# A change to a kernel

A Trainium2 kernel in raw Bass. Each change is traced through the code before it is run; then its result is given, and at the end why.

## The inputs

From the reference program:

~~~python
D_MODEL = 1024
BATCH = 1
SEQ = 1024
DEPTH = 2
CHUNK = 64
CONV_WIDTH = 512
CONV_GROUPS = 8
CONV_K = 3
RWKV_WIDTH = 512
RWKV_HEAD = 64
RWKV_HEADS = RWKV_WIDTH // RWKV_HEAD
D_DECAY_LORA = 64
D_AAA_LORA = 64
D_GATE_LORA = 128
A_COLS = 3 * CONV_WIDTH
RWKV_COLS = 3 * RWKV_WIDTH + D_DECAY_LORA + D_AAA_LORA + D_GATE_LORA
EVEN_IN_COLS = A_COLS + RWKV_COLS
EVEN_MIX_WIDTH = CONV_WIDTH + RWKV_WIDTH
N_HEADS = 16
N_KV_HEADS = 2
GROUP = N_HEADS // N_KV_HEADS
HEAD_DIM = 64
WINDOW = 128
WINDOW_CHUNKS = WINDOW // CHUNK
BAND = WINDOW_CHUNKS * CHUNK
QKV_COLS = (N_HEADS + 2 * N_KV_HEADS) * HEAD_DIM
D_FF = 4 * D_MODEL
EPS = 1e-6
LNX_EPS = 64e-5
NEG_INF = -1e30
N_EVEN = (DEPTH + 1) // 2
N_ODD = DEPTH // 2
kernel_name = "hybrid_conv_rwkv7_swa_sink_encoder"
_drawn_inputs = setup_inputs
def setup_inputs(seed: int = 0) -> dict:
    key = jax.random.key(seed)
    ks = jax.random.split(key, 32)
    nrm = lambda k, shape, scale: jax.random.normal(k, shape, jnp.float32) * scale
    d = D_MODEL
    return {
        "x": nrm(ks[0], (BATCH, SEQ, d), 1.0),
        "norm_mix": 1.0 + nrm(ks[1], (DEPTH, d), 0.02),
        "norm_mlp": 1.0 + nrm(ks[2], (DEPTH, d), 0.02),
        "mlp_up": nrm(ks[3], (DEPTH, d, D_FF), d ** -0.5),
        "mlp_down": nrm(ks[4], (DEPTH, D_FF, d), D_FF ** -0.5),
        "w_in_ab": nrm(ks[5], (N_EVEN, d, EVEN_IN_COLS), d ** -0.5),
        "conv_w": nrm(ks[6], (N_EVEN, CONV_K, CONV_WIDTH), CONV_K ** -0.5),
        "shift_mu": jax.random.uniform(ks[7], (N_EVEN, RWKV_COLS), jnp.float32),
        "w0": jax.random.uniform(ks[8], (N_EVEN, RWKV_WIDTH), jnp.float32, -3.0, 1.0),
        "w_decay2": nrm(ks[9], (N_EVEN, D_DECAY_LORA, RWKV_WIDTH), 0.5 * D_DECAY_LORA ** -0.5),
        "a0": nrm(ks[10], (N_EVEN, RWKV_WIDTH), 0.1),
        "w_aaa2": nrm(ks[11], (N_EVEN, D_AAA_LORA, RWKV_WIDTH), 0.5 * D_AAA_LORA ** -0.5),
        "w_gate2": nrm(ks[12], (N_EVEN, D_GATE_LORA, RWKV_WIDTH), D_GATE_LORA ** -0.5),
        "k_k": 0.85 + nrm(ks[13], (N_EVEN, RWKV_WIDTH), 0.05),
        "k_a": 1.0 + nrm(ks[14], (N_EVEN, RWKV_WIDTH), 0.05),
        "r_k": nrm(ks[15], (N_EVEN, RWKV_HEADS, RWKV_HEAD), 0.1),
        "lnx_w": 1.0 + nrm(ks[16], (N_EVEN, RWKV_WIDTH), 0.02),
        "lnx_b": nrm(ks[17], (N_EVEN, RWKV_WIDTH), 0.02),
        "w_out_ab": nrm(ks[18], (N_EVEN, EVEN_MIX_WIDTH, d), EVEN_MIX_WIDTH ** -0.5),
        "w_qkv": nrm(ks[19], (N_ODD, d, QKV_COLS), d ** -0.5),
        "q_gain": 1.0 + nrm(ks[20], (N_ODD, HEAD_DIM), 0.02),
        "k_gain": 1.0 + nrm(ks[21], (N_ODD, HEAD_DIM), 0.02),
        "sinks": nrm(ks[22], (N_ODD, N_HEADS), 0.5),
        "w_o": nrm(ks[23], (N_ODD, N_HEADS * HEAD_DIM, d), (N_HEADS * HEAD_DIM) ** -0.5),
    }
def setup_inputs(seed=0):
    import zlib
    import numpy as np
    out = dict(_drawn_inputs(seed))
    spreads = {}
    factors = {'w_decay2': 3.162,
     'a0': 3.376,
     'k_k': 8.0,
     'k_a': 3.184,
     'lnx_w': 8.0,
     'lnx_b': 8.0,
     'q_gain': 8.0,
     'k_gain': 8.0,
     'sinks': 4.662}
    for name, (base, spread) in spreads.items():
        noise = np.random.default_rng([zlib.crc32(name.encode()), seed]).standard_normal(out[name].shape)
        drawn = base * np.exp(spread * noise) if base else spread * noise
        out[name] = __import__('jax').numpy.asarray(drawn.astype(out[name].dtype))
    for name, factor in factors.items():
        out[name] = (out[name] * factor).astype(out[name].dtype)
    return out
~~~

## The kernel

This version passes the check below. Parts that the changes do not touch are left out, as marked.

~~~python
from contextlib import ExitStack
import numpy as np
import concourse.bass as bass
from concourse import mybir
from concourse.alu_op_type import AluOpType as ALU
ACT = mybir.ActivationFunctionType
AXX = mybir.AxisListType.X
F32 = mybir.dt.float32
F32R = mybir.dt.float32r
P = 128
D = 1024
S = 1024
KD = D // P
HALF = 512
NT = S // P
RH = 64
# ... lines 17 to 20 left out
LEVELS = 6
# ... lines 22 to 25 left out
C_ID, C_BLK, C_ONE, C_MU, C_MX, C_M0, C_RST, C_DIST = 0, 128, 256, 384, 640, 1408, 1536, 2048
C_END = C_DIST + 2 * WIN
# ... lines 28 to 31 left out
STAGE = {"in": (0, 0), "out": (26, 26), "mlp0": (34, 34), "qkv": (98, 130), "wo": (108, 140),
# ... lines 33 to 37 left out
def shape_constants():
# ... lines 39 to 46 left out
    for k in range(LEVELS):
        b = 2 << k
        c[:, C_MX + k * P:C_MX + (k + 1) * P] = (
# ... lines 50 to 59 left out
def hybrid_trunk(nc, x, norm_mix, norm_mlp, mlp_up, mlp_down, w_in_ab, conv_w, shift_mu, w0,
# ... lines 61 to 80 left out
    CON = at("constants", [C_END], 189)
# ... lines 82 to 97 left out
    AR = at("a_r_dec", [2, 4, 2, P], 32)
# ... lines 99 to 103 left out
    TOK = at("token_major", [4, 4 * P], 60)
    MTRB = at("mt_rb", [8, 2, P], 68)
    NTRK = at("nt_rk", [8, 2, P], 76)
# ... lines 107 to 111 left out
    XL = at("x_level", [8, P], 180)
    SS = at("state", [4, P], 184)
    SP_ = at("state_in", [4, P], 186)
    NV = at("nv_part", [4 * P], 104)
    UU = at("u_part", [4 * P], 106)
    T0, T1, T2, T3, T4 = (at(f"prep_t{n}", [4, P], 108 + 2 * n) for n in range(5))
# ... lines 118 to 131 left out
    with ExitStack() as ctx:
        PS = ctx.enter_context(nc.psum_tensor("ps", [P, 8, HALF], F32))
        def sem(name):
            return ctx.enter_context(nc.semaphore(name))
# ... lines 136 to 149 left out
        ident = CON[:, C_ID:C_ID + P]
        blk = CON[:, C_BLK:C_BLK + P]
        ones = CON[:, C_ONE:C_ONE + P]
        def vb(row, n=4, m=P):
            return VT[:, row:row + n].unsqueeze(2).to_broadcast([P, n, m])
        def over(ap, n):
            return ap.unsqueeze(1).to_broadcast([P, n, ap.shape[1]])
        def acc(a_slot, half=None):
            return (PS[:, 2 * a_slot:2 * a_slot + 2, :] if half is None
                    else PS[:, 2 * a_slot + half, :])
# ... lines 160 to 178 left out
        def load_stage(sp, name, src, units):
            u0, _ = STAGE[name]
# ... lines 181 to 183 left out
        def load_mlp(sp, l):
            u0, _ = STAGE[f"mlp{l}"]
# ... lines 186 to 219 left out
        acc_banks67 = PS[:, 6:8, :].rearrange("p b n -> p (b n)")
# ... lines 221 to 245 left out
        def norm_pool(pool, name):
            base = 13 * (NORMS[name] - 1)
            TT = nc.gpsimd.tensor_tensor
            for k in range(KD - 1):
# ... lines 250 to 252 left out
                TT((ST1 if k else ST2)[:, 0:S], X[:, k], X[:, k], ALU.mult).then_inc(sq_pool, 1)
                if k:
                    pool.wait_ge(sq_pool, base + 2 * k)
                    TT(ST2[:, 0:S], ST2[:, 0:S], ST1[:, 0:S], ALU.add).then_inc(sq_pool, 1)
        def norm_act(act, name, row):
            n, f = NORMS[name], H_FILL[name]
            act.wait_ge(acc_done, STAGE[name][1] + 2)
            for k in range(KD):
# ... lines 261 to 265 left out
                if k == 3:
                    act.wait_ge(ss_tok, n)
                    rms_root(act, PS[:, 4, 0:NT])
# ... lines 269 to 271 left out
        def rms_spread(act, n):
            act.wait_ge(rinv_tr, n + 1)
            nc.scalar.copy(RI[:, :], PS[:, 4:6, :].rearrange("p b n -> p (b n)")).then_inc(ri_done, 1)
# ... lines 275 to 290 left out
        def norm_between(t, name):
            n = NORMS[name]
            def sums():
                t.wait_ge(ss_add, n)
                for tile in range(NT):
                    m = nc.tensor.matmul(PS[:, 4, tile:tile + 1], ST2[:, tile * P:tile * P + P], ones[:, 0:1],
# ... lines 297 to 305 left out
        def bank(n):
            return PS[:, n, :].rearrange("p (a m) -> p a m", m=P)
# ... lines 308 to 385 left out
                    dve.wait_ge(acc_free[q], 3 * i + q + 3)
                    cu = ST2
                    nc.vector.tensor_tensor(cu[:, 2:S + 2], ST1[:, 0:S], WA[:, :], ALU.mult).then_inc(conv_step, 1)
                    dve.wait_ge(conv_step, 4 * g + 1)
                    dve.wait_ge(gl_free, g + 1)
                    nc.vector.tensor_scalar(GL[:, :], cu[:, 2:S + 2], w[2], None, ALU.mult).then_inc(conv_step, 1)
                    for n in (1, 0):
                        dve.wait_ge(conv_step, 4 * g + 3 - n)
                        nc.vector.scalar_tensor_tensor(GL[:, :], cu[:, n:S + n], w[n], GL[:, :], ALU.mult,
                                                       ALU.add).then_inc(conv_step, 1)
                    dve.wait_ge(conv_step, 4 * g + 4)
                    nc.vector.tensor_tensor(GL[:, :], GL[:, :], ST0[:, 0:S], ALU.mult).then_inc(conv_done, 1)
            dve.wait_ge(conv_done, 5)
            nc.vector.memset(ST0[:, 0:1], 0.0).then_inc(shift_zero, 1)
            nc.vector.memset(ST1[:, 0:1], 0.0).then_inc(shift_zero, 1)
            dve.wait_ge(shift_zero, 2)
            with dve.Fori(0, 6) as i:
                for j in range(2):
                    split_lo(dve, 1 - j, 12 + 2 * i + j + 1)
                    shift(dve, 2 * i + j, j, 6 + i, RKV[:, bass.ds(2 * i + j, 1), :])
            split_lo(dve, 1, 25)
            dve.wait_ge(gl_free, 5)
            shift(dve, 12, 0, 12, WA[:, :].unsqueeze(1))
            shift(dve, 13, 1, 12, GL[:, :].unsqueeze(1))
        def shift(dve, n, slot, half, dst):
            st = (ST0, ST1)[slot]
            dve.wait_ge(acc_done, 2 * half + slot + 3)
            dve.wait_ge(shift_done, n + 1)
            scale_out(dve, st[:, 1:S + 1], slot)
            dve.wait_ge(acc_free[slot], half + 2)
            nc.vector.tensor_tensor(dst, st[:, 0:S].unsqueeze(1), st[:, 1:S + 1].unsqueeze(1), ALU.subtract)\
                .then_inc(shift_diff, 1)
            dve.wait_ge(shift_diff, n + 1)
            mu = VT[:, bass.ds(V_MU + n, 1)]
            nc.vector.scalar_tensor_tensor(dst, dst, mu, st[:, 1:S + 1].unsqueeze(1), ALU.mult, ALU.add)\
                .then_inc(shift_done, 1)
        class Track:
            def __init__(self, name, steps):
                self.sem, self.steps, self.next = sem(name), steps, 0
            def done(self, instruction, step):
                assert self.steps[self.next] == step, (self.steps[self.next], step)
                self.next = (self.next + 1) % len(self.steps)
                instruction.then_inc(self.sem, 1)
# ... lines 429 to 439 stand in the diff
                            (("y", 0), ("y", 1), ("dt", 0), ("dtt", 0), ("dt", 1), ("dtt", 1))
                            if not (w == "dt" and k == LEVELS - 1)]
# ... lines 442 to 451 stand in the diff
        out_dve = Track("out_dve", ["d", "rcp", "m1", "m4", "yb"])
        out_pool = Track("out_pool", ["m2"])
        state_zero, ar_zero = sem("state_zero"), sem("a_r_pads_zero")
        def part(c, first):
            return RKV[:, first:first + 4, bass.ds(c * P, P)]
# ... lines 457 to 463 stand in the diff
        def is_first(c):
            return at_start(c, 1)
        def head_sums(ps, src):
            for p in range(NP_):
                m = nc.tensor.matmul(ps[:, 2 * p:2 * p + 2], src[:, p], blk[:, 0:P:RH], start=True, stop=True)
            return m
        def spread_back(ps, src):
            for p in range(NP_):
                m = nc.tensor.transpose(ps[:, p], src[:, p], ident)
            return m
        def by_head(ap, cols):
            return (ap.rearrange("p a (g m) -> p (a g) m", m=RH), cols.unsqueeze(2).to_broadcast([P, 2 * NP_, RH]))
        def prep_pool_step(pool, e, s, place):
            TT = nc.gpsimd.tensor_tensor
            if place == HEAD[0]:
                if not is_first(e):
                    prep_pe.wait(pool, e - 1, "za")
                    waited(pool, "pool")
                prep_pool.done(nc.gpsimd.tensor_copy(WAG[:, :], WA[:, bass.ds(e * P, P)]), "wag")
            if place == 0:
                prep_pool.done(nc.gpsimd.tensor_copy(VC[:, s], part(e, 8)), "vc")
            if place == 1:
# ... lines 486 to 496 stand in the diff
                prep_dve.wait(pool, e, "bon")
                prep_pool.done(TT(BON[:, s], BON[:, s], vb(V_LB), ALU.add), "lb")
        def prep_pe_step(t, e, s, place):
            if place == HEAD[0]:
                prep_pool.wait(t, e, "wag")
                for p in range(4):
                    m = nc.tensor.matmul(bank(7)[:, p], LOR[:, 0, p * P:(p + 1) * P], WAG[:, :],
                                         start=True, stop=True)
                prep_pe.done(m, "zw")
            if place == HEAD[1]:
                prep_dve.wait(t, e, "zws")
                for p in range(4):
                    m = nc.tensor.matmul(bank(7)[:, p], LOR[:, 1, p * P:(p + 1) * P], WAG[:, :],
                                         start=True, stop=True)
                prep_pe.done(m, "za")
            if place == 0:
                prep_dve.wait(t, e, "zas")
                if not is_first(e):
                    solve_act.wait(t, e - 1, "nv")
                prep_act.wait(t, e, "sq")
                prep_pe.done(head_sums(PS[:, 7], T6), "n2")
            if place == 2:
                prep_act.wait(t, e, "spread")
                prep_pe.done(spread_back(bank(7), T6), "nt")
            if place == 4:
                prep_dve.wait(t, e, "kkn")
                prep_pool.wait(t, e, "rk2")
                prep_pe.done(nc.tensor.matmul(bank(7), blk, T7[:, :], start=True, stop=True), "bon")
        def prep_act_step(act, e, s, place):
            A = nc.scalar.activation
            if place == HEAD[0]:
                prep_dve.wait(act, e, "kkr")
                prep_act.done(A(T6[:, :], T5[:, :], ACT.Square), "sq")
                prep_dve.wait(act, e, "zws")
                prep_act.done(A(T0[:, :], T0[:, :], ACT.Sigmoid), "sw")
            if place == HEAD[1]:
                prep_dve.wait(act, e, "zas")
                prep_act.done(A(T1[:, :], T1[:, :], ACT.Sigmoid), "a")
            if place == 0:
                prep_dve.wait(act, e, "dx")
                prep_act.done(A(GS[:, s], GSR[:, :], ACT.Exp, scale=-KAPPA), "g")
# ... lines 538 to 545 stand in the diff
                prep_dve.wait(act, e, "rcp")
                dst, src = by_head(T6[:, :], NR[:, :])
# ... lines 548 to 554 stand in the diff
                    rows = slice(RH * par, RH * par + RH)
                    prep_act.done(nc.scalar.copy(ARP[rows, :, par], AR[rows, s]), f"pad{par}")
        def prep_dve_step(dve, e, s, place):
            V, TT, STT = prep_dve, nc.vector.tensor_tensor, nc.vector.scalar_tensor_tensor
            k = part(e, 4)
            if place == HEAD[0]:
                if not is_first(e):
                    V.wait(dve, e - 1, "bon")
                V.done(TT(T5[:, :], k, vb(V_KK), ALU.mult), "kkr")
                prep_pe.wait(dve, e, "zw")
                V.done(TT(T0[:, :], bank(7), vb(V_W0), ALU.add), "zws")
            if place == HEAD[1]:
                prep_pe.wait(dve, e, "za")
                V.done(TT(T1[:, :], bank(7), vb(V_A0), ALU.add), "zas")
            if place == HEAD[2]:
                prep_act.wait(dve, e, "sw")
                flat = lambda ap: ap.rearrange("p a n -> p (a n)")
                V.done(nc.vector.tensor_tensor_scan(flat(T2[:, :]), CON[:, C_RST:C_RST + 4 * P], flat(T0[:, :]),
                                                    0.0, ALU.mult, ALU.add), "scan")
                V.wait(dve, e, "scan")
                V.done(nc.vector.tensor_copy(GSR[:, 0], T2[:, :, 63]), "mid")
                V.wait(dve, e, "mid")
                V.done(TT(GSR[:, 1], T2[:, :, 127], GSR[:, 0], ALU.subtract), "end")
# ... lines 578 to 606 stand in the diff
        def out_pe_step(t, o, place):
            if place == 0:
                solve_act.wait(t, o, "o")
                out_pe.done(nc.tensor.matmul(bank(6), blk, part(o, 4), start=True, stop=True), "mean")
            if place == 1:
# ... lines 612 to 618 stand in the diff
                out_dve.wait(t, o, "m1")
                for p in range(4):
                    m = nc.tensor.matmul(bank(6)[:, p], LOR[:, 2, p * P:(p + 1) * P], GL[:, bass.ds(o * P, P)],
                                         start=True, stop=True)
                out_pe.done(m, "gate")
        def out_act_step(act, o, place):
            if place == 0:
                out_dve.wait(act, o, "d")
                waited(act, "act")
                out_act.done(nc.scalar.activation(SQO, part(o, 4), ACT.Square), "sq")
            if place == 1:
                out_pe.wait(act, o, "var")
                out_act.done(nc.scalar.activation(VR[:, :], PS[:, 6, 0:2 * NP_], ACT.Sqrt, bias=VT[:, 91:92],
                                                  scale=1.0 / RH), "sd")
            if place == "root":
                out_dve.wait(act, o, "rcp")
                dst, src = by_head(SQO, VR[:, :])
                out_act.done(nc.scalar.copy(dst, src), "spread")
        def out_pool_step(pool, o, place):
            oo = part(o, 4)
            if place == 4:
                out_dve.wait(pool, o, "m1")
                waited(pool, "pool")
                out_pool.done(nc.gpsimd.tensor_tensor(oo, oo, vb(V_LW), ALU.mult), "m2")
# ... lines 643 to 662 stand in the diff
                O.done(TT(part(o, 0), oo, bank(6), ALU.mult), "yb")
        def chunk_pe(t, c, s, prep, outp):
            T, MM, TR = solve_pe, nc.tensor.matmul, nc.tensor.transpose
            prep_dve.wait(t, c, "bon")
            prep_pool.wait(t, c, "rk2")
            for q in range(4):
                for p in range(4):
                    src = (AR[:, s, p, 0], BK[:, s, 0, p], BK[:, s, 1, p], VC[:, s, p])[q]
                    m = TR(bank(q)[:, p], src, ident)
                T.done(m, f"tok{q}")
            if prep:
                prep_pe_step(t, c + 1, 1 - s, HEAD[0])
            prep_act.wait(t, c, "pad1")
            for q in two:
                for b in two:
                    if q == 0 and b == 0:
                        if not is_first(c):
                            solve_dve.wait(t, c - 1, "s1")
                    elif q == 0:
                        solve_act.wait(t, c, "tok3")
                    elif b == 0:
                        solve_act.wait(t, c, "tok1")
                    else:
                        solve_dve.wait(t, c, "m0")
                    for j in two:
                        m = MM(PS[:, PRODUCT_BANK[q, b] + j].rearrange("p (g a m) -> p g a m", g=2, m=P),
                               BK[:, s, q, 2 * b + j], ARP[:, 2 * b + j], start=True, stop=True)
                    T.done(m, f"p{q + 1}_{b}")
                if q == 0 and prep:
                    prep_pe_step(t, c + 1, 1 - s, HEAD[1])
            for b in two:
                solve_pool.wait(t, c, f"tt_{b}")
                solve_dve.wait(t, c, f"n{b}")
                for j in range(4):
                    m = TR(bank(3 * b)[:, j], TIT[:, 4 * b + j], ident)
                T.done(m, f"t0_{b}")
                if b == 0:
                    solve_dve.wait(t, c, "n1")
                    if prep:
                        prep_dve.wait(t, c + 1, "zas")
                    for h in range(8):
                        m = MM(PS[:, 7, RH * h:RH * h + RH], NTRK[:, h, 0], TOK[:, 3, RH * h:RH * h + RH],
# ... lines 705 to 716 stand in the diff
                        solve_dve.wait(t, c, f"t{k - 1}_{b}")
# ... lines 718 to 723 stand in the diff
                        solve_dve.wait(t, c, f"tt{k - 1}_{b}")
                    if k < LEVELS - 1:
                        for j in range(4):
                            m = MM(bank(3 * b + 1)[:, j], TIT[:, 4 * b + j], YL[:, 4 * b + j],
                                   start=True, stop=True)
                        T.done(m, f"dt{k}_{b}")
# ... lines 730 to 735 stand in the diff
                    lo = RH * (h % 2)
                    m = MM(PS[lo:lo + RH, 0, P * (h // 2):P * (h // 2) + P], TOK[:, 0, RH * h:RH * h + RH],
                           TIT[:, h], start=True, stop=True)
            T.done(m, "wt")
# ... lines 740 to 761 stand in the diff
                       skip_group_check=True)
            T.done(m, "s")
            for h in range(8):
                lo = RH * (h % 2)
                m = MM(PS[lo:lo + RH, 6, P * (h // 2):P * (h // 2) + P], UU[:, RH * h:RH * h + RH],
                       MTRB[:, h, 1], start=False, stop=True, skip_group_check=True)
            T.done(m, "o")
        def chunk_act(act, c, s, prep, outp):
            T = solve_act
            for q in range(4):
                solve_pe.wait(act, c, f"tok{q}")
                T.done(nc.scalar.copy(TOK[:, q], PS[:, q]), f"tok{q}")
            if prep:
                for place in HEAD:
                    prep_act_step(act, c + 1, 1 - s, place)
            solve_pe.wait(act, c, "t0_0")
            T.done(nc.scalar.copy(heads(TI, 0), bank(0)), "t0_0")
            solve_pe.wait(act, c, "nv")
            T.done(nc.scalar.copy(NV[:, :], PS[:, 7]), "nv")
            solve_pe.wait(act, c, "t0_1")
            T.done(nc.scalar.copy(heads(TI, 1), bank(3)), "t0_1")
            for k in range(LEVELS):
                for b in two:
                    solve_pe.wait(act, c, f"y{k}_{b}")
                    T.done(nc.scalar.copy(heads(YL, b), bank(3 * b)), f"y{k}_{b}")
                for place in (k, "root") if k == 1 else (k,):
                    if outp:
                        out_act_step(act, c - 1, place)
                    if prep:
                        prep_act_step(act, c + 1, 1 - s, place)
            solve_pe.wait(act, c, "wt")
            T.done(nc.scalar.copy(WT[:, :], bank(0)), "wt")
            solve_pe.wait(act, c, "z")
            T.done(nc.scalar.copy(ZZ[:, :], PS[:, 1]), "z")
            solve_pe.wait(act, c, "o")
            waited(act, "act")
            T.done(nc.scalar.copy(part(c, 4), bank(6)), "o")
        PRODUCT_BANK = {(0, 0): 4, (0, 1): 2, (1, 0): 0, (1, 1): 4}
        def chunk_dve(dve, c, s, prep, outp):
            T, TT = solve_dve, nc.vector.tensor_tensor
            if prep:
                prep_dve_step(dve, c + 1, 1 - s, HEAD[0])
            if not is_first(c):
                solve_pe.wait(dve, c - 1, "o")
            for q, dst in ((0, MTRB), (1, NTRK)):
                for b in two:
                    solve_pe.wait(dve, c, f"p{q + 1}_{b}")
                    T.done(TT(dst[:, 4 * b:4 * b + 4].rearrange("p h a m -> p h (a m)"),
                              PS[:, PRODUCT_BANK[q, b]:PRODUCT_BANK[q, b] + 2].rearrange(
                                  "p j (g m) -> p (j g) m", g=2),
# ... lines 812 to 817 stand in the diff
            if is_first(c):
                dve.wait_ge(state_zero, 1)
            else:
                T.wait(dve, c - 1, "s")
            T.done(TT(SP_[:, :], SS[:, :], G1M[:, s], ALU.mult), "s_in")
            for k in range(LEVELS):
                for b in two:
                    if k < LEVELS - 1:
                        solve_pe.wait(dve, c, f"dt{k}_{b}")
# ... lines 827 to 836 stand in the diff
            solve_pe.wait(dve, c, "s")
            T.done(TT(SS[:, :], bank(4), SP_[:, :], ALU.add), "s1")
            T.wait(dve, c, "s1")
            T.done(TT(SS[:, :], SS[:, :], GS[:, s, 1].unsqueeze(2).to_broadcast([P, 4, P]), ALU.mult), "s")
        def chunk_pool(pool, c, s, prep, outp):
            T, TT = solve_pool, nc.gpsimd.tensor_tensor
            if prep:
                prep_pool_step(pool, c + 1, 1 - s, HEAD[0])
            if not is_first(c):
                solve_pe.wait(pool, c - 1, "o")
            for b in two:
                solve_dve.wait(pool, c, f"m{b}")
                T.done(TT(heads(TIT, b), MTRB[:, 4 * b:4 * b + 4, 0], over(CON[:, C_M0:C_M0 + P], 4), ALU.mult),
                       f"i{b}")
# ... lines 851 to 859 stand in the diff
                    out_pool_step(pool, c - 1, k)
                if prep:
                    prep_pool_step(pool, c + 1, 1 - s, k)
            if prep:
                prep_pool_step(pool, c + 1, 1 - s, "end")
        def recurrence(engine, chunk, prep_step, out_step, before_last=None, beside_last=None):
            for place in PLACES:
                prep_step(engine, 0, 0, place)
            chunk(engine, 0, 0, True, False)
            with engine.Fori(0, (NT - 2) // 2) as i:
                for j in two:
                    chunk(engine, 2 * i + (1 + j), 1 - j, True, True)
            if before_last:
                before_last()
            chunk(engine, NT - 1, 1, False, True)
            for place in PLACES:
                out_step(engine, NT - 1, place)
# ... lines 877 to 883 stand in the diff
            if k == 0:
                act.wait_ge(ya_back, 16)
            if k == 4:
                out_dve.wait(act, NT - 1, "yb")
            nc.scalar.copy(Hh[:, k], mixed_source(k)).then_inc(h_hi, 1)
            if k == 0:
                split_hi(act, 0, 13, 28)
        def mixed_dve(dve, k):
            h_lo_split(dve, 1, k, mixed_source(k))
            if k == 0:
                split_lo(dve, 0, 26)
        def beside(step):
            return lambda place: [step(k) for k in SPLIT_AT.get(place, ())]
        qk_sq, qk_ms, qk_sd, qk_rc, qk_ex, qk_tr, qk_norm = (
            sem("qk_squared"), sem("qk_mean_square"), sem("qk_root"), sem("qk_inverted"), sem("qk_expanded"),
            sem("qk_inverse_transposed"), sem("qk_normed"))
        k2_in, v_tr, v_tok = sem("k2_in"), sem("v_transposed"), sem("v_token_major")
        SQB = (SQ[:, 0:S], ST2[:, 0:S])
        STB = (ST0[:, 0:S], ST1[:, 0:S])
        def qkv_pe(t):
            u0, a0_ = STAGE["qkv"]
            def unit(j, slot, half, between, ready=None):
                product(t, slot, slot, a0_ // 2 + half, u0 + j, 8, P, 0, Hh, Hl, ready=ready, between=between)
            def mean_square(n, slot):
                t.wait_ge(qk_sq, n + 1)
                for tile in range(NT):
                    m = nc.tensor.matmul(PS[:, 4, 2 * tile:2 * tile + 2], SQB[slot][:, tile * P:tile * P + P],
                                         blk[:, 0:P:RH], start=True, stop=True)
                m.then_inc(qk_ms, 1)
            def spread(n, slot):
                t.wait_ge(qk_ex, n + 1)
                t.wait_ge(qk_norm, n + 2)
                for tile in range(NT):
                    m = nc.tensor.transpose(bank(6 + tile // 4)[:, tile % 4], SQB[slot][:, tile * P:tile * P + P], ident)
                m.then_inc(qk_tr, 1)
            def norm_steps(n, slot):
                return {3: lambda: mean_square(n, slot), 6: lambda: spread(n, slot)}
            def v_transposes():
                t.wait_ge(acc_free[1], a0_ // 2 + 2)
                t.wait_ge(pads_zero, 3)
                t.wait_ge(qk_norm, 3)
                for n in range(9):
                    m = nc.tensor.transpose(bank((6, 7, 5)[n // 4])[:, n % 4], VP[:, P * n:P * n + P], ident)
                m.then_inc(v_tr, 1)
# ... lines 928 to 937 left out
        def qkv_act(act):
            u0, a0_ = STAGE["qkv"]
            def inverse_root(n, slot):
# ... lines 941 to 943 left out
                nc.scalar.activation(QR[:, :], PS[:, 4, 0:2 * NT], ACT.Sqrt, bias=VT[:, 90:91], scale=1.0 / RH)\
# ... lines 945 to 962 left out
        def qkv_dve(dve):
# ... lines 964 to 984 left out
            for kv in two:
# ... lines 986 to 1007 left out
        q_pool = Track("q_tile_copied", ["q"])
        v_pool = Track("v_tile_copied", ["v"])
        p_pool = Track("probs_pool", ["p1", "p3"])
        sc_pe = Track("score_pe", [f"sc{g}" for g in range(4)])
        pv_pe = Track("value_pe", [f"t{w}{g}" for g in range(4) for w in "ab"] + ["pv"])
        sc_dve = Track("score_dve", [f"{w}{g}" for g in range(4) for w in ("b", "max", "neg")] + ["sink"])
        pv_dve = Track("value_dve", ["den", "rcp", "p0", "e0", "e1", "p2", "e2", "e3"])
        sc_act = Track("score_act", [f"e{g}" for g in range(4)] + ["sink"])
        pv_act = Track("value_act", [f"e{g}" for g in range(4)] + ["o0", "o1"])
        ptb_zero, nsnk_ok = sem("probs_rest_zero"), sem("minus_sinks_ready")
        slopes = [2.0 ** (-8.0 * (h + 1) / NQ) for h in range(NQ)]
        def score_banks(g):
            return PS[:, 2 * (g % 2):2 * (g % 2) + 2, 0:2 * WIN]
# ... lines 1021 to 1030 left out
        def score_products(t, tile, s, g):
# ... lines 1032 to 1037 left out
            for j in two:
# ... lines 1039 to 1055 left out
        def value_products(t, tile, s):
# ... lines 1057 to 1063 left out
            for kv in range(NKV):
                for n, pt in enumerate((PTA, PTB)):
                    for par in two:
                        o = PS[RH * par:RH * par + RH, 6 + kv].rearrange("p (a m) -> p a m", m=P)
# ... lines 1068 to 1080 left out
        def round_dve(dve, new, old, s):
            o = 1 - s
            first = C_DIST + WIN if at_start(new, 1) else C_DIST
            dist = CON[:, first:first + WIN]
# ... lines 1085 to 1156 left out
        def attention(engine, one_round):
            one_round(engine, 0, None, 0)
            one_round(engine, 1, 0, 1)
            with engine.Fori(0, (NT - 4) // 2) as i:
                for j in two:
# ... lines 1162 to 1177 left out
        def x_banks(tile):
            return PS[:, 2 * (tile % 2):2 * (tile % 2) + 2, :].rearrange("p b (k n) -> p (b k) n", n=P)
        @block.sync
        def _(sp):
            sp.dma_start(CON[:, 0:C_MU], consts[:, 0:C_MU]).then_inc(const_in, 16)
# ... lines 1183 to 1195 left out
            for half in two:
# ... lines 1197 to 1203 left out
            sp.dma_start(CON[:, C_MU:C_DIST], consts[:, C_MU:C_DIST]).then_inc(late_in, 16)
# ... lines 1205 to 1209 left out
            with sp.Fori(0, 7) as i:
                for j in two:
                    load_unit(sp, j, 12 + 2 * i + j, win[:, :, bass.ds(i * 256 + (1536 + P * j), P)])
            solve_pe.wait(sp, NT - 1, "p2_1")
# ... lines 1214 to 1217 left out
            sp.dma_start(CON[:, C_DIST:], consts[:, C_DIST:]).then_inc(dist_in, 16)
            for j in two:
                load_unit(sp, j, u0 + j, wqkv[:, :, S + P * j:S + P * j + P])
            with sp.Fori(0, 4) as i:
                for j in two:
# ... lines 1223 to 1226 left out
            for j in two:
                sp.sem_inc(out_dma[j], 16)
            with sp.Fori(0, NT // 2) as i:
                for j in two:
# ... lines 1231 to 1233 left out
            for j in two:
                sp.wait_ge(out_dma[j], 16 * (NT // 2 + 1))
        @block.gpsimd
        def _(pool):
# ... lines 1238 to 1257 left out
            def ya_read():
                prep_pool.wait(pool, NT - 1, "vc")
# ... lines 1260 to 1268 left out
            for kv in two:
# ... lines 1270 to 1279 left out
        def _(act):
# ... lines 1281 to 1314 left out
            residual_done(act, "end")
            with act.Fori(0, NT // 2) as i:
                for j in two:
# ... lines 1318 to 1321 left out
        def _(t):
# ... lines 1323 to 1326 left out
            nc.tensor.transpose(PS[:, 7, 0:V_ROWS], VROW[0:V_ROWS, :], ident[0:V_ROWS, 0:V_ROWS]).then_inc(vec_t, 1)
# ... lines 1328 to 1336 left out
            with t.Fori(1, 13) as i:
                for j in two:
                    product(t, j, j, i, 2 * i + j, 8, P, 0, Hh, Hl)
            t.wait_ge(late_in, 16 * N_LATE)
            recurrence(t, chunk_pe, prep_pe_step, out_pe_step)
# ... lines 1342 to 1349 left out
            with t.Fori(0, NT // 2) as i:
                for j in two:
# ... lines 1352 to 1357 left out
        def _(dve):
            dve.sem_inc(w_lo, 2)
            for j in two:
# ... lines 1361 to 1368 left out
            nc.vector.tensor_copy(VT[:, 0:V_ROWS], PS[:, 7, 0:V_ROWS]).then_inc(vec_ok, 1)
# ... lines 1370 to 1389 left out
            recurrence(dve, chunk_dve, prep_dve_step, lambda e, o, place: out_dve_step(e, o, 1, place),
# ... lines 1391 to 1409 left out
            with dve.Fori(0, NT // 2) as i:
                for j in two:
                    dve.wait_ge(out_tr, 2 * i + j + 3)
                    dve.wait_ge(out_dma[j], 16 * i + 16)
                    for q in two:
# ... lines 1415 to 1432 left out
~~~

## The check

Each version is built for the chip and then run in the instruction-level simulator with its race detector on. The run must end, and the outputs must be finite and agree with the reference within bounds. A version can fail by a data race, a semaphore race, a deadlock, NaN or inf, wrong values, a read of memory that it has not written, or a refusal by the build. The simulator fills memory that was never written with NaN and refuses most reads of bytes that still belong to an earlier tile.

## Change 1, to the kernel above

~~~diff
--- before.py
+++ after.py
@@ -429,11 +429,11 @@
             def wait(self, engine, chunk, step):
                 engine.wait_ge(self.sem, len(self.steps) * chunk + (self.steps.index(step) + 1))
         two = (0, 1)
-        prep_pool = Track("prep_pool", ["wag", "vc", "g1m", "r_dec", "rk", "rk2", "lb"])
+        prep_pool = Track("prep_pool", ["wag", "vc", "g1m", "rk", "rk2", "lb"])
         prep_pe = Track("prep_pe", ["zw", "za", "n2", "nt", "bon"])
         prep_act = Track("prep_act", ["sq", "sw", "a", "g", "e1", "e2", "e1x", "nrm", "spread", "pad0", "pad1"])
         prep_dve = Track("prep_dve", ["kkr", "zws", "zas", "scan", "mid", "end", "d", "dx", "ka", "k2", "max", "rcp",
-                                      "kkn", "a_dec", "b0", "b_dec", "k_dec", "bon"])
+                                      "r_dec", "kkn", "a_dec", "b0", "b_dec", "k_dec", "bon"])
         solve_pe = Track("solve_pe", ["tok0", "tok1", "tok2", "tok3", "p1_0", "p1_1", "p2_0", "p2_1", "t0_0", "nv",
                                       "t0_1"]
                          + [f"{w}{k}_{b}" for k in range(LEVELS) for w, b in
@@ -442,10 +442,10 @@
                          + ["wt", "z", "u", "s", "o"])
         solve_act = Track("solve_act", ["tok0", "tok1", "tok2", "tok3", "t0_0", "nv", "t0_1"]
                           + [f"y{k}_{b}" for k in range(LEVELS) for b in two] + ["wt", "z", "o"])
-        solve_dve = Track("solve_dve", ["m0", "m1", "n0", "n1", "s_in"]
+        solve_dve = Track("solve_dve", ["m0", "m1", "n0", "n1", "x0_0", "x0_1", "s_in"]
                           + [f"{w}{k}_{b}" for k in range(LEVELS) for b in two for w in ("t", "tt")
                              if not (w == "t" and k == LEVELS - 1)] + ["u", "s1", "s"])
-        solve_pool = Track("solve_pool", ["i0", "tt_0", "i1", "tt_1", "x0_0", "x0_1"]
+        solve_pool = Track("solve_pool", ["i0", "tt_0", "i1", "tt_1"]
                            + [f"x{k}_{b}" for k in range(1, LEVELS) for b in two])
         out_pe = Track("out_pe", ["mean", "var", "vt", "gate"])
         out_act = Track("out_act", ["sq", "sd", "spread"])
@@ -457,7 +457,9 @@
         def heads(ap, b):
             return ap[:, 4 * b:4 * b + 4]
         HEAD = ("before the masks", "between the masks", "after the masks")
-        PLACES = HEAD + (0, 1, "root", 2, 3, 4, 5, "end")
+        LEVEL = tuple((k, b) for k in range(LEVELS) for b in two)
+        PLACES = HEAD + LEVEL[0:2] + (0,) + LEVEL[2:4] + (1, "root") + sum(
+            ((k,) + LEVEL[2 * k:2 * k + 2] if k != 4 else LEVEL[8:10] + (4,) for k in (2, 3, 4, 5)), ()) + ("end",)
         SQO = ZZ.rearrange("p (a m) -> p a m", m=P)
         def at_start(tile, n):
             return isinstance(tile, int) and tile < n
@@ -486,11 +488,11 @@
                 prep_act.wait(pool, e, "e1")
                 prep_pool.done(TT(G1M[:, s], over(blk, 4), GS[:, s, 0].unsqueeze(2).to_broadcast([P, 4, P]),
                                   ALU.mult), "g1m")
-                prep_pool.done(TT(AR[:, s, :, 1], T2[:, :], part(e, 0), ALU.mult), "r_dec")
             if place == 2:
                 prep_dve.wait(pool, e, "k2")
                 waited(pool, "pool")
                 prep_pool.done(TT(T7[:, :], T0[:, :], part(e, 0), ALU.mult), "rk")
+            if place == 3:
                 prep_pool.wait(pool, e, "rk")
                 prep_pool.done(TT(T7[:, :], T7[:, :], vb(V_RK), ALU.mult), "rk2")
             if place == "end":
@@ -538,8 +540,8 @@
                 prep_act.done(A(T2[:, :], T3[:, :], ACT.Exp, scale=-KAPPA), "e1")
                 prep_act.wait(act, e, "e1")
                 prep_act.done(A(T3[:, :], T3[:, :], ACT.Exp, scale=KAPPA), "e2")
+            if place == 1:
                 prep_act.done(A(T4[:, :], T4[:, :], ACT.Exp, scale=-KAPPA), "e1x")
-            if place == 1:
                 prep_pe.wait(act, e, "n2")
                 prep_act.done(A(NR[:, :], PS[:, 7, 0:2 * NP_], ACT.Sqrt), "nrm")
             if place == "root":
@@ -548,7 +550,6 @@
                 prep_act.done(nc.scalar.copy(dst, src), "spread")
             if place == 5:
                 prep_dve.wait(act, e, "a_dec")
-                prep_pool.wait(act, e, "r_dec")
                 if not is_first(e):
                     solve_pe.wait(act, e - 1, "p2_1")
                 for par in two:
@@ -578,29 +579,35 @@
                 V.done(TT(T3[:, :], T2[:, :], GSR[:, 0].unsqueeze(2).to_broadcast([P, 4, P]), ALU.subtract), "d")
                 V.wait(dve, e, "d")
                 V.done(TT(T4[:, :], T3[:, :], T0[:, :], ALU.subtract), "dx")
-            if place == 0:
+            if place == (0, 1):
                 prep_act.wait(dve, e, "a")
                 V.wait(dve, e, "dx")
                 V.done(STT(T0[:, :], T1[:, :], -1.0, vb(V_KA), ALU.add, ALU.mult), "ka")
+            if place == (1, 0):
                 V.wait(dve, e, "ka")
                 V.done(STT(T0[:, :], T0[:, :], 1.0, k, ALU.add, ALU.mult), "k2")
-            if place == 1:
+            if place == (1, 1):
                 prep_act.wait(dve, e, "nrm")
                 V.done(nc.vector.tensor_scalar(NR[:, :], NR[:, :], 1e-12, None, ALU.max), "max")
                 V.wait(dve, e, "max")
                 V.done(nc.vector.reciprocal(NR[:, :], NR[:, :]), "rcp")
-            if place == 3:
+            if place == (2, 0):
+                V.done(TT(AR[:, s, :, 1], part(e, 0), T2[:, :], ALU.mult), "r_dec")
+            if place == (3, 0):
                 prep_pe.wait(dve, e, "nt")
                 V.done(TT(T5[:, :], T5[:, :], bank(7), ALU.mult), "kkn")
+            if place == (3, 1):
                 V.wait(dve, e, "kkn")
                 V.done(STT(AR[:, s, :, 0], T5[:, :], -1.0, T4[:, :], ALU.mult, ALU.mult), "a_dec")
+            if place == (4, 0):
                 V.wait(dve, e, "a_dec")
                 V.done(TT(T5[:, :], T5[:, :], T1[:, :], ALU.mult), "b0")
-            if place == 4:
+            if place == (4, 1):
                 V.wait(dve, e, "b0")
                 V.done(TT(BK[:, s, 0], T5[:, :], T3[:, :], ALU.mult), "b_dec")
+            if place == (5, 0):
                 V.done(TT(BK[:, s, 1], T0[:, :], T3[:, :], ALU.mult), "k_dec")
-            if place == 5:
+            if place == (5, 1):
                 prep_pe.wait(dve, e, "bon")
                 prep_pool.wait(dve, e, "vc")
                 V.done(TT(BON[:, s], bank(7), VC[:, s], ALU.mult), "bon")
@@ -612,7 +619,7 @@
                 out_act.wait(t, o, "sq")
                 out_dve.wait(t, o, "d")
                 out_pe.done(head_sums(PS[:, 6], SQO), "var")
-            if place == 3:
+            if place == 2:
                 out_act.wait(t, o, "spread")
                 out_pe.done(spread_back(bank(6), SQO), "vt")
             if place == 4:
@@ -643,20 +650,21 @@
         def out_dve_step(dve, o, s, place):
             O, TT = out_dve, nc.vector.tensor_tensor
             oo = part(o, 4)
-            if place == 0:
+            if place == (0, 0):
                 out_pe.wait(dve, o, "mean")
                 O.done(nc.vector.scalar_tensor_tensor(oo, bank(6), -1.0 / RH, oo, ALU.mult, ALU.add), "d")
-            if place == 1:
+            if place == (1, 1):
                 out_act.wait(dve, o, "sd")
                 O.done(nc.vector.reciprocal(VR[:, :], VR[:, :]), "rcp")
-            if place == 3:
+            if place == (3, 0):
                 out_pe.wait(dve, o, "vt")
                 O.done(TT(oo, oo, bank(6), ALU.mult), "m1")
-            if place == 5:
+            if place == (4, 1):
                 out_pool.wait(dve, o, "m2")
                 prep_pool.wait(dve, o, "lb")
                 waited(dve, "dve")
                 O.done(TT(oo, oo, BON[:, s], ALU.add), "m4")
+            if place == (5, 0):
                 O.wait(dve, o, "m4")
                 out_pe.wait(dve, o, "gate")
                 waited(dve, "dve")
@@ -705,12 +713,8 @@
                                start=True, stop=True)
                     T.done(m, "nv")
             for k in range(LEVELS):
-                if outp:
-                    out_pe_step(t, c - 1, k)
-                if prep:
-                    prep_pe_step(t, c + 1, 1 - s, k)
                 for b in two:
-                    solve_pool.wait(t, c, f"x{k}_{b}")
+                    (solve_pool if k else solve_dve).wait(t, c, f"x{k}_{b}")
                     if k == 0:
                         solve_act.wait(t, c, f"t0_{b}")
                     else:
@@ -718,6 +722,10 @@
                     for j in range(4):
                         m = MM(bank(3 * b)[:, j], XL[:, 4 * b + j], TI[:, 4 * b + j], start=True, stop=True)
                     T.done(m, f"y{k}_{b}")
+                if outp:
+                    out_pe_step(t, c - 1, k)
+                if prep:
+                    prep_pe_step(t, c + 1, 1 - s, k)
                 for b in two:
                     solve_act.wait(t, c, f"y{k}_{b}")
                     if k > 0:
@@ -730,6 +738,9 @@
                     for j in range(4):
                         m = MM(bank(3 * b + 2)[:, j], YL[:, 4 * b + j], TIT[:, 4 * b + j], start=True, stop=True)
                     T.done(m, f"dtt{k}_{b}")
+            for p in range(4):
+                MM(bank(4)[:, p], TOK[:, 2, P * p:P * p + P], TOK[:, 3, P * p:P * p + P], start=(p == 0),
+                   stop=False, skip_group_check=True)
             for b in two:
                 solve_dve.wait(t, c, f"tt{LEVELS - 1}_{b}")
                 for h in range(4 * b, 4 * b + 4):
@@ -740,22 +751,19 @@
             for h in range(8):
                 m = MM(PS[:, 1, RH * h:RH * h + RH], TIT[:, h], NV[:, RH * h:RH * h + RH], start=True, stop=True)
             T.done(m, "z")
-            for p in range(4):
-                MM(bank(4)[:, p], TOK[:, 2, P * p:P * p + P], TOK[:, 3, P * p:P * p + P], start=(p == 0),
-                   stop=False, skip_group_check=True)
+            if outp:
+                out_dve.wait(t, c - 1, "yb")
+            for h in range(8):
+                lo = RH * (h % 2)
+                MM(PS[lo:lo + RH, 6, P * (h // 2):P * (h // 2) + P], TOK[:, 3, RH * h:RH * h + RH],
+                   NTRK[:, h, 1], start=(h < 2), stop=False, skip_group_check=True)
             solve_act.wait(t, c, "wt")
             solve_dve.wait(t, c, "s_in")
             for p in range(4):
                 m = MM(bank(3)[:, p], WT[:, p], SP_[:, p], start=True, stop=True)
             T.done(m, "u")
-            if outp:
-                out_dve.wait(t, c - 1, "yb")
             for p in range(4):
-                MM(bank(6)[:, p], SP_[:, p], AR[:, s, p, 1], start=(p == 0), stop=False, skip_group_check=True)
-            for h in range(8):
-                lo = RH * (h % 2)
-                MM(PS[lo:lo + RH, 6, P * (h // 2):P * (h // 2) + P], TOK[:, 3, RH * h:RH * h + RH],
-                   NTRK[:, h, 1], start=False, stop=False, skip_group_check=True)
+                MM(bank(6)[:, p], SP_[:, p], AR[:, s, p, 1], start=False, stop=False, skip_group_check=True)
             solve_dve.wait(t, c, "u")
             for p in range(4):
                 m = MM(bank(4)[:, p], TOK[:, 1, P * p:P * p + P], UU[:, P * p:P * p + P], start=False, stop=True,
@@ -812,6 +820,9 @@
                               over(CON[:, C_MU:C_MU + 2 * P], 4), ALU.mult), f"{'mn'[q]}{b}")
                 if q == 0 and prep:
                     prep_dve_step(dve, c + 1, 1 - s, HEAD[1])
+            for b in two:
+                T.done(TT(heads(XL, b), MTRB[:, 4 * b:4 * b + 4, 0], over(CON[:, C_MX:C_MX + P], 4), ALU.mult),
+                       f"x0_{b}")
             if prep:
                 prep_dve_step(dve, c + 1, 1 - s, HEAD[2])
             prep_pool.wait(dve, c, "g1m")
@@ -827,10 +838,10 @@
                         T.done(TT(heads(TI, b), heads(TI, b), bank(3 * b + 1), ALU.add), f"t{k}_{b}")
                     solve_pe.wait(dve, c, f"dtt{k}_{b}")
                     T.done(TT(heads(TIT, b), heads(TIT, b), bank(3 * b + 2), ALU.add), f"tt{k}_{b}")
-                if outp:
-                    out_dve_step(dve, c - 1, 1 - s, k)
-                if prep:
-                    prep_dve_step(dve, c + 1, 1 - s, k)
+                    if outp:
+                        out_dve_step(dve, c - 1, 1 - s, (k, b))
+                    if prep:
+                        prep_dve_step(dve, c + 1, 1 - s, (k, b))
             solve_pe.wait(dve, c, "u")
             solve_act.wait(dve, c, "z")
             T.done(TT(UU[:, :], PS[:, 3], ZZ[:, :], ALU.add), "u")
@@ -851,9 +862,8 @@
                 T.wait(pool, c, f"i{b}")
                 T.done(TT(heads(TIT, b), heads(TIT, b), over(ident, 4), ALU.add), f"tt_{b}")
             for k in range(LEVELS):
-                for b in two:
-                    if k > 0:
-                        solve_pe.wait(pool, c, f"y{k - 1}_{b}")
+                for b in two if k else ():
+                    solve_pe.wait(pool, c, f"y{k - 1}_{b}")
                     T.done(TT(heads(XL, b), MTRB[:, 4 * b:4 * b + 4, 0],
                               over(CON[:, C_MX + k * P:C_MX + (k + 1) * P], 4), ALU.mult), f"x{k}_{b}")
                 if outp:
@@ -877,7 +887,7 @@
                 if beside_last:
                     beside_last(place)
         ya_back = sem("ya_back")
-        SPLIT_AT = {0: (0, 1), "root": (2,), 3: (3,)}
+        SPLIT_AT = {(0, 1): (0, 1), "root": (2,), (3, 1): (3,)}
         def mixed_source(k):
             return RKV[:, k + 8] if k < 4 else RKV[:, k - 4]
         def mixed_act(act, k):
~~~

### Trace

1. Hunks in order.
 - Tracks: `r_dec` moves from `prep_pool` to `prep_dve`, after `rcp`. `x0_0`, `x0_1` move from `solve_pool` to `solve_dve`, after `n1`.
 - `PLACES` gains (k, b) pairs.
 - Pool: `r_dec` is removed and `rk2` goes to place 3.
 - ACT: `e1x` goes to place 1, and the `prep_pool` `r_dec` wait before the pads is removed.
 - DVE prep and out steps are spread over the pairs (T0, T3, T4, T5, NR, AR, BK, bank 7; VR, bank 6).
 - PE: `vt` goes to place 2. The out/prep steps come after the `y` products. The TOK2/TOK3 product (bank 4) and the NTRK product (bank 6, now with the start flag) come earlier.
 - DVE: two XL writes after the masks. Pool loop: no level 0.
 - `SPLIT_AT` is rekeyed.

2. Track order. `done` asserts the sequence. Prep on DVE gives kkr, zws, zas, scan, mid, end, d, dx, then ka at (0,1), k2 at (1,0), max and rcp at (1,1), r_dec at (2,0), kkn at (3,0), a_dec at (3,1), b0 at (4,0), b_dec at (4,1), k_dec at (5,0), bon at (5,1). This matches the list. `PLACES` evaluates to HEAD, (0,0), (0,1), 0, (1,0), (1,1), 1, root, 2, (2,0), (2,1), 3, (3,0), (3,1), (4,0), (4,1), 4, 5, (5,0), (5,1), end, so the prologue keeps each engine's order. ACT gives g, e1, e2, then e1x, nrm. `solve_dve` gives m0, m1, n0, n1, x0_0, x0_1, s_in. No assertion fires.

3. `r_dec` on DVE: is T2 ready? At (1,1) DVE waits for ACT `nrm`, and that count includes `e1`. The T2 rewrite by the next `scan` follows `V.wait(dve, e - 1, "bon")`, which covers `r_dec`. AR slot s was last read in chunk e-2, and DVE has passed `solve_pe.wait(dve, c - 1, "o")`. The pads copy both halves of AR; ACT waits for `a_dec`, which counts after `r_dec`. The removed Pool wait is thus replaced.

4. `e1x` later: `a_dec` reads T4 at (3,1), after DVE's wait for `nrm`, a later count than `e1x`. Ordered. `rk2` at place 3 keeps `prep_pool.wait(pool, e, "rk")`, and PE asks for it at place 4.

5. Can the moved steps form a cycle? Middle chunk: PE issues y0, mean and n2, then dt0/dtt0. DVE does d at (0,0), ACT does sq, and PE place 1 after y1 gives var. ACT's sd and nrm feed DVE (1,1), which also needs dtt1_1; PE reaches that without waiting for rcp. ACT `spread` then releases PE place 2 (`vt`, `nt`), and DVE (3,0) gives m1 and kkn. PE place 4 gives gate and bon, and Pool place 4 gives m2 for DVE (4,1). DVE (5,0) gives yb, asked for by PE only after dtt5_1. Every wait points backwards, so there is no cycle.

6. Bank 4 early: `dt4_1` was read by DVE `t4_1`, and PE waited for `t{k - 1}_{b}` at k=5, b=1, before the new product. Level 5 issues no dt. Closed by that wait.

7. Bank 6: NTRK products now open it with `start=(h < 2)`. Head 0 writes partitions 0-63, head 1 writes 64-127. By the Trainium skill's PSUM page a start clears the bits of the whole bank on the written quadrants only, so each half is cleared once; heads 2..7 overwrite other columns with clear bits, and the SP_/AR products then add everywhere. `out_dve.wait(t, c - 1, "yb")` precedes them, and `s_in` precedes the SP_ reads. Values hold.

8. XL on DVE. For chunk c:
 - XL reuse: the old readers (y5 of c-1) are covered by `solve_pe.wait(dve, c - 1, "o")`. Pool's x1 write waits for y0, and PE waited for `solve_dve` x0.
 - MTRB read: x0_b reads `MTRB[:, 4 * b:4 * b + 4, 0]`, written by DVE `m{b}`. Pool had `solve_dve.wait(pool, c, f"m{b}")`. The new DVE lines have no wait at all. Does another wait imply it?
 - m0: `n1` follows `solve_pe.wait(dve, c, "p2_1")`, and PE issues p2_1 after `solve_dve.wait(t, c, "m0")`. So m0 is covered, and x0_0 is ordered.
 - m1: between m1 and x0_1 DVE waits for `za` (if prep), p2_0 and p2_1. PE before `za` waited for `zws`, issued before m0. Before p2_0 it waited for ACT `tok1`, before p2_1 for m0. With 4 mask counts, m0 is the first and m1 the second; up to p2_1 PE asks only for the first. Pool waits for m1, but DVE waits for nothing from Pool after it before x0_1. The first DVE wait on Pool, `g1m`, comes later, and in chunk 0 it concerns the prologue.
 So m1's write of MTRB heads 4..7 and x0_1's read are joined by queue order alone, in every chunk.

9. Does queue order suffice? The VectorE page says the DRAIN does not make a same-engine read-after-write safe, and that a semaphore or one intervening DVE op removes the stale read. Here n0, n1 and x0_0 intervene, so the silicon would likely read right values. A detector that orders by semaphores is another matter. The kernel's other printed lines point to a strict one: `T.wait(dve, c - 1, "s")` guards SS although kkr, zws and both mask pairs come between, and `V.wait(dve, e - 1, "bon")` guards T5 across the chunk edge. `V.wait(dve, e, "a_dec")` guards even a write after a read. No printed DVE pair was found with neither a wait nor a chain.

10. Tail: `SPLIT_AT` (0,1) comes before place 0, so ACT's `mixed_act(0)` now precedes its wait for `out_dve` `d`. The Hh write is then ordered after PE `o`, but no longer after DVE's last `s`, which touches SS and GS. The addresses of Hh and GS are left out, so this stays open. DVE keeps `d` at (0,0) before its split at (0,1).

11. Weighing. Cycles, values, bank reuse and track order hold. The one printed hole is m1 to x0_1 on MTRB, present on every schedule from chunk 0; finite values would follow even so. The forecast is a reported data race, with doubt because in-order DVE work with ops between may be accepted.

Verdict before the run: it fails with a data race (chance of passing: 30 in 100).

### Result

The version failed with a data race.

~~~text
RaceCondition: Single-core race (core 0)
READ(mt_rb_87) without proper synchronization with prior op WRITE(mt_rb_87) which is DVE instruction #145, but this READ is only synchronized with DVE instructions through #144.
Prior Instruction I-7944 : DVE TensorTensor wait:S[solve_pe]>=6 out=[dt.float32@mt_rb_87_set+1024:[[2048, 128], [1, 1024]]] in=[dt.float32@ps_set+1024:[[4096, 128], [1, 1024]], dt.float32@constants_63_set+384:[[2432, 128], [0, 4], [1, 256]]] op=AluOpType.mult  update:S[solve_dve]++1
Current Instruction I-7952 : DVE TensorTensor out=[dt.float32@x_level_94_set+512:[[1024, 128], [1, 512]]] in=[dt.float32@mt_rb_87_set+1024:[[2048, 128], [256, 4], [1, 128]], dt.float32@constants_63_set+640:[[2432, 128], [0, 4], [1, 128]]] op=AluOpType.mult  update:S[solve_dve]++1
~~~

## Trying a fix

Step 8 found it. Instruction #145, I-7944, is the `m1` write of `mt_rb_87`; I-7952 is the `x0_1` read, synchronized only through #144, `m0`. The repair supplies a DVE wait on `m{b}` immediately before each XL product.

~~~diff
--- before.py
+++ after.py
@@ -822,4 +822,5 @@
                     prep_dve_step(dve, c + 1, 1 - s, HEAD[1])
             for b in two:
+                T.wait(dve, c, f"m{b}")
                 T.done(TT(heads(XL, b), MTRB[:, 4 * b:4 * b + 4, 0], over(CON[:, C_MX:C_MX + P], 4), ALU.mult),
                        f"x0_{b}")
~~~

The wait counts `m1` before `x0_1` reads heads 4 to 7, in every chunk. Both awaited increments come from earlier DVE instructions, so no cycle or count change arises. The other moved DVE pairs are covered by waits or later counts. A second fault may remain in the tail, where `mixed_act(0)` may now write Hh before DVE's last `s`; the addresses are left out. Passing is the likelier outcome. Chance of passing: 77 in 100.

The patched version passed the check.

The pass confirms that the missing count was `m1` and that the early `SPLIT_AT` keys survive this check; the patched version was not run on a chip. The patch cures the fault and keeps the whole change. The `m0` wait adds no order, since `p2_1` already proves `m0`. Pool's own `m{b}` wait is not replaced: it still stands before `i{b}`. One wait for `m1` before the loop would give the same order.

## Why change 1 failed

The rule comes from the message: DVE issue order does not synchronize a read with an earlier DVE write. Before the change, Pool's wait on `m{b}` stood ahead of its level 0 products and protected both reads of MTRB.

On a chip only the checker objects. The Trainium skill's VectorE page says that one intervening DVE op removed the measured stale same-engine read, and here `n0`, `n1` and `x0_0` always intervene. The message is stricter than that measurement. No chip run was made.

The trace in hindsight. The forecast before the first run was right, and step 8 decided it. Step 9 left open whether in-order DVE work with ops between would be accepted; the result settles that it is not. Step 10 rested on left-out addresses. The patched version keeps the early `SPLIT_AT` keys and passes, so the check finds no fault in the earlier Hh write.

To carry over. When an operation moves from one engine to the engine that produced its input, carry over its wait on the producer's count, unless another wait or an explicit drain already proves the producer complete. To tell, check which exact count any indirect chain through another engine proves: here it proved `m0` and stopped one short of `m1`.
